# A change to a kernel

A Trainium2 kernel in raw Bass. Each change is traced through the code before it is run; then its result is given, and at the end why.

## The inputs

From the reference program:

~~~python
D_MODEL = 4096
BATCH = 1
SEQ = 256
DEPTH = 2
HEAD_DIM = 128
GRID_W = 64
Q_BLOCK = 128
NORM_EPS = 1e-6
NEG_INF = -1e30
A_HEADS = 16
A_KV_HEADS = 4
ROPE_THETA = 10000.0
B_HEADS = 16
NA_ROWS_MAX = 8
NA_COLS = 16
C_HEADS = 32
C_KV_HEADS = 8
C_WINDOW = 128
A_Q = A_HEADS * HEAD_DIM
A_KV = A_KV_HEADS * HEAD_DIM
B_W = B_HEADS * HEAD_DIM
AB_WIDTH = A_Q + B_W
AB_IN = A_Q + 2 * A_KV + 3 * B_W + AB_WIDTH
C_Q = C_HEADS * HEAD_DIM
C_KV = C_KV_HEADS * HEAD_DIM
C_IN = C_Q + 2 * C_KV + C_Q
N_EVEN = (DEPTH + 1) // 2
N_ODD = DEPTH // 2
kernel_name = "hybrid_gqa_natten_swa_gated_encoder"
_drawn_inputs = setup_inputs
def setup_inputs(seed: int = 0) -> dict:
    key = jax.random.key(seed)
    ks = jax.random.split(key, 12)
    f32 = jnp.float32
    x = jax.random.normal(ks[0], (BATCH, SEQ, D_MODEL), f32)
    norm_w = 1.0 + 0.02 * jax.random.normal(ks[1], (DEPTH, D_MODEL), f32)
    w_in_ab = jax.random.normal(ks[2], (N_EVEN, D_MODEL, AB_IN), f32) * D_MODEL ** -0.5
    w_out_ab = jax.random.normal(ks[3], (N_EVEN, AB_WIDTH, D_MODEL), f32) * AB_WIDTH ** -0.5
    q_norm_a = 1.0 + 0.02 * jax.random.normal(ks[4], (N_EVEN, HEAD_DIM), f32)
    k_norm_a = 1.0 + 0.02 * jax.random.normal(ks[5], (N_EVEN, HEAD_DIM), f32)
    rpb_b = 0.1 * jax.random.normal(ks[6], (N_EVEN, B_HEADS, 2 * NA_ROWS_MAX - 1, 2 * NA_COLS - 1), f32)
    w_in_c = jax.random.normal(ks[7], (N_ODD, D_MODEL, C_IN), f32) * D_MODEL ** -0.5
    w_out_c = jax.random.normal(ks[8], (N_ODD, C_Q, D_MODEL), f32) * C_Q ** -0.5
    sink_c = 0.5 * jax.random.normal(ks[9], (N_ODD, C_HEADS), f32)
    final_norm_w = 1.0 + 0.02 * jax.random.normal(ks[10], (D_MODEL,), f32)
    return {"x": x, "norm_w": norm_w, "w_in_ab": w_in_ab, "w_out_ab": w_out_ab,
            "q_norm_a": q_norm_a, "k_norm_a": k_norm_a, "rpb_b": rpb_b,
            "w_in_c": w_in_c, "w_out_c": w_out_c, "sink_c": sink_c,
            "final_norm_w": final_norm_w}
def setup_inputs(seed=0):
    import zlib
    import numpy as np
    out = dict(_drawn_inputs(seed))
    spreads = {}
    factors = {'norm_w': 8.0,
     'q_norm_a': 8.0,
     'k_norm_a': 8.0,
     'rpb_b': 7.11,
     'sink_c': 5.417,
     'final_norm_w': 2.852}
    for name, (base, spread) in spreads.items():
        noise = np.random.default_rng([zlib.crc32(name.encode()), seed]).standard_normal(out[name].shape)
        drawn = base * np.exp(spread * noise) if base else spread * noise
        out[name] = __import__('jax').numpy.asarray(drawn.astype(out[name].dtype))
    for name, factor in factors.items():
        out[name] = (out[name] * factor).astype(out[name].dtype)
    return out
~~~

## The kernel

This version passes the check below. Parts that the changes do not touch are left out, as marked.

~~~python
from contextlib import ExitStack
import numpy as np
import concourse.bass as bass
from concourse import mybir
ALU = mybir.AluOpType
ACT = mybir.ActivationFunctionType
AX_X = mybir.AxisListType.X
F32 = mybir.dt.float32
F32R = mybir.dt.float32r
P = 128
SEQ = 256
TT = SEQ // P
DM = 4096
KC = DM // P
HD = 128
GRP = 512
HB = GRP // HD
EPS = 1e-6
SCALE = float(HD) ** -0.5
# ... lines 20 to 23 left out
A_HEADS, A_KV_HEADS, B_HEADS, C_HEADS, C_KV_HEADS = 16, 4, 16, 32, 8
# ... lines 25 to 27 left out
A_K = A_HEADS * HD
A_V = A_K + A_KV_HEADS * HD
# ... lines 30 to 33 left out
C_Q = 0
C_K = C_HEADS * HD
C_V = C_K + C_KV_HEADS * HD
C_GATE = C_V + C_KV_HEADS * HD
NB = KC
LATE = 2
EARLY = KC // 2 - LATE
BLOCKS = ([(0, c) for c in range(EARLY)] + [(1, c) for c in range(EARLY)]
          + [(0, EARLY + c) for c in range(LATE)] + [(1, EARLY + c) for c in range(LATE)])
DONE0 = BLOCKS.index((0, KC // 2 - 1)) + 1
# ... lines 44 to 51 stand in the diff
QB = 32
NQ = P // QB
HEAD_X = 3 * TT
TURN_X = TT * HB
BOTH_TURNS = ((0, 0, 2, 5), (1, 3, 6, 9))
K_NORM_TURN, K_TURN = (0, 5, 7, 10), (0, 0, 2, 5)
A_TURN, C_TURN = (1, 25, 28, 31), (1, 24, 28, 31)
K_ROPE_AT, Q_ROPE_AT = (0, 1, 2, 3, 4), (17, 18, 19, 23, 24)
SP_LEAD = 5
HEAD_STEP = 1
HEAD_GAP = 6
BIAS_AT = range(4, 28, HEAD_GAP)
TO_PROBS, TO_TURN, TO_FETCH, TO_HI, TO_PT, TO_PV, TO_Y, TO_REST = 1, 2, 4, 6, 7, 7, 8, 9
# ... lines 65 to 70 stand in the diff
class Pair:
    def __init__(self, w, cols, out, side, before, batch=None, x_batch=None, v=None):
        self.w, self.cols, self.out, self.side, self.before = w, cols, out, side, before
        self.batch0, self.x_batch0, self.v0 = batch, x_batch, v
        self.turns = BOTH_TURNS if side in ("qk", "h") else ()
        if side in ("k_norm", "k"):
            self.turns += (K_NORM_TURN if side == "k_norm" else K_TURN,)
        if out == "qg":
            self.turns += (A_TURN if w == "in_ab" else C_TURN,)
        self.x_uses = len(self.turns)
        self.second_uses = sum(turn[0] for turn in self.turns)
        self.blocks = IN_TURN if out == "qg" else BLOCKS
        self.done0 = self.blocks.index((0, KC // 2 - 1)) + 1
    def at(self, i):
        self.i = i
        self.n = self.n0 + self.n_step * i
# ... lines 87 to 94 left out
def plan():
    g = GRP
# ... lines 97 to 102 left out
    loops = [
        (1, [Pair("in_ab", ((A_K, 0), (A_V, 0)), "kv", "none", None)]),
# ... lines 105 to 117 left out
        (1, [Pair("out_c", out_cols(0), "x2", "C", "qg", batch=15)]),
        (2, [Pair("out_c", out_cols(1), "x2", "none", "x2")]),
        (1, [Pair("out_c", out_cols(3), "x2", "none", "x2")]),
    ]
    n = x = second = 0
    for rounds, pairs in loops:
        x_step, second_step = sum(p.x_uses for p in pairs), sum(p.second_uses for p in pairs)
        at_x, at_second = x, second
        for k, p in enumerate(pairs):
            p.n0, p.n_step, p.x00, p.x_step = n + k, len(pairs), at_x, x_step
            p.last = False
# ... lines 129 to 134 left out
    loops[-1][1][0].last = True
    return loops
PLAN = plan()
ATTN_PAIRS = {p.batch0: p for _, pairs in PLAN for p in pairs if p.batch0 is not None}
H_FIRST_X = next(p.x00 for _, pairs in PLAN for p in pairs if p.side == "h")
X1_FIRST = next(p.n0 for _, pairs in PLAN for p in pairs if p.out == "x1")
X2_FIRST = next(p.n0 for _, pairs in PLAN for p in pairs if p.out == "x2")
# ... lines 142 to 154 left out
def turns_at(p, b, stage, lead=0):
    return [(m, turn[0]) for m, turn in enumerate(p.turns) if turn[stage] + lead == b]
def rope_at(p, b):
    if p.side == "k_norm" and b in K_ROPE_AT:
        return K_ROPE_AT.index(b), True
    if p.out == "qg" and p.w == "in_ab" and b in Q_ROPE_AT:
        return Q_ROPE_AT.index(b), False
    return None
def ahead(p, b):
    if p.last and b + AHEAD >= NB:
        return None
    return p.n * NB + b + AHEAD, (b + AHEAD) % RING
# ... lines 167 to 170 left out
def build(nc, x, x_cols, w_in_ab, w_out_ab, w_in_c, w_out_c, norm_cols, q_norm, k_norm, final_w, bias_b, sinks,
          cos_c, sin_c, neg_dist_c, slopes_c, out):
    weights = {"in_ab": w_in_ab, "out_ab": w_out_ab, "in_c": w_in_c, "out_c": w_out_c}
# ... lines 174 to 179 left out
    with ExitStack() as ctx:
# ... lines 181 to 191 left out
        h_hi, h_at = place("h_hi", [P, KC, SEQ], F32R)
        h_lo, _ = place("h_lo", [P, KC, SEQ], F32R)
        y_hi, y_at = place("y_hi", [P, KC, SEQ], F32R)
        y_lo, _ = place("y_lo", [P, KC, SEQ], F32R)
        raw, _ = place("raw", [P, RING, 2, GRP], F32)
        w_hi, _ = place("w_hi", [P, RING, 2, GRP], F32R)
        w_lo, _ = place("w_lo", [P, RING, 2, GRP], F32R)
        za, _ = place("za", [P, TT, GRP], F32)
        zb, _ = place("zb", [P, TT, GRP], F32)
# ... lines 201 to 204 left out
        v_hi, _ = place("v_hi", [P, TT, GRP], F32R)
        v_lo, _ = place("v_lo", [P, TT, GRP], F32R)
# ... lines 207 to 213 left out
        norm_w, _ = place("norm_w", [P, 2, KC], F32)
# ... lines 215 to 233 left out
        xT, _ = place("xT", [P, KC, SEQ], F32, at=y_at)
        x_in, _ = place("x_in", [P, TT, DM], F32, at=y_at + KC * SEQ * 4)
        spin, _ = place("spin", [P, GRP], F32R, at=p_at)
        x_fin, _ = place("x_fin", [P, TT, DM], F32, at=h_at)
        fin_w, _ = place("fin_w", [P, DM], F32, at=h_at + TT * DM * 4)
        swap, _ = place("swap", [P, TT, GRP], F32, at=q_at)
# ... lines 240 to 245 left out
        rope_swap, _ = place("rope_swap", [P, TT, GRP], F32, at=y_at + (KC - HB) * SEQ * 4)
# ... lines 247 to 251 left out
        proj = [[ctx.enter_context(nc.psum_tensor(f"proj{g}{t}", [P, GRP], F32)) for t in range(TT)]
                for g in range(2)]
        sc_ps = ctx.enter_context(nc.psum_tensor("sc_ps", [P, TT, SEQ], F32))
        o_ps = ctx.enter_context(nc.psum_tensor("o_ps", [P, SEQ], F32))
        flat = lambda tile: tile[:].rearrange("p a x r -> p (a x r)")
        by_tokens = lambda ap: ap.rearrange("p q t r -> p t q r")
        gateT = by_tokens(head_land[:, :, 2 * TT:])
        q_of = lambda tile, i, t: tile[:, t * HB + i]
        def k_of(tile, kv):
            heads = tile[:].rearrange("p (t h) n -> p t h n", t=TT)
            return heads[:, :, kv] if isinstance(kv, int) else \
                heads[:, :, bass.ds(kv, 1)].rearrange("p t a n -> p t (a n)")
        def sem(name):
            return ctx.enter_context(nc.semaphore(name))
        x_loaded = [sem(f"x_loaded{k}") for k in range(DM // GRP)]
        xT_loaded = [sem(f"xT_loaded{k}") for k in range(len(XT_PIECES))]
        half_loaded = [sem("half_loaded0"), sem("half_loaded1")]
        norm_loaded = sem("norm_loaded")
        tables_loaded = sem("tables_loaded")
        raw_loaded = [sem(f"raw_loaded{k}") for k in range(RING)]
        bias_loaded = sem("bias_loaded")
        dist_loaded = sem("dist_loaded")
        res_loaded = [sem("res_loaded0"), sem("res_loaded1")]
        x1_stored = [sem("x1_stored0"), sem("x1_stored1")]
        fin_loaded = sem("fin_loaded")
        out_stored = sem("out_stored")
        hi_ready = sem("hi_ready")
        lo_ready = sem("lo_ready")
        block_done = sem("block_done")
        last_tile = sem("last_tile")
        drained = [sem("drained0"), sem("drained1")]
        spin_set = sem("spin_set")
        half_w_hi = sem("half_w_hi")
        half_w_lo = sem("half_w_lo")
        half_h_hi = sem("half_h_hi")
        half_h_lo = sem("half_h_lo")
        first_hi = sem("first_hi")
        first_split = sem("first_split")
# ... lines 290 to 326 left out
                return (za, zb)[k], (k_stage, h_stage)[k], None, None
            if p.side == "qk":
                return (za, zb)[k], (q_stage, k_stage)[k], (qT_hi, kT_hi)[k], (qT_lo, kT_lo)[k]
            return za, (k_stage, q_stage)[k], (kT_hi, qT_hi)[k], (kT_lo, qT_lo)[k]
        block = ctx.enter_context(nc.Block())
        @block.sync
        def _(sp):
            def load_x(k):
                cols = slice(k * GRP, (k + 1) * GRP)
                sp.dma_start(x_in[:, :, cols], x_rows[:, :, cols]).then_inc(x_loaded[k], 16)
# ... lines 337 to 345 stand in the diff
                sp.dma_start(norm_bc[:, 0], q_norm.partition_broadcast(P)).then_inc(tables_loaded, 16)
                sp.dma_start(norm_bc[:, 1], k_norm.partition_broadcast(P)).then_inc(tables_loaded, 16)
                sp.dma_start(sink[:], sinks.partition_broadcast(P)).then_inc(tables_loaded, 16)
                sp.dma_start(slope[:], slopes_c).then_inc(tables_loaded, 16)
            def load_bias(p, i):
                head = (p.batch - 4) * HB + i
                sp.wait_ge(maxima, maxima_after("B", p.batch * HB + i - 1))
                src = bias_b[bass.ds(head, 1)].rearrange("a (t p) k -> p (a t) k", p=P)
                sp.dma_start(bias[:], src).then_inc(bias_loaded, 16)
            def put_turn(p, m, k):
                sp.wait_ge(turned, p.x0 + m + 1)
                _, stage, _, _ = turn_tiles(p, k)
                for q in range(NQ):
                    rows = slice(q * QB, (q + 1) * QB)
                    sp.dma_start(group_turn[k, :, :, q].rearrange("j a n -> a j n"),
                                 stage[rows].rearrange("p j x r -> p j (x r)")).then_inc(turn_out[k], 16)
            def put_head(p, i):
                sp.wait_ge(head_turned, p.batch * HB + i + 1)
                for q in range(NQ):
                    rows = slice(q * QB, (q + 1) * QB)
                    sp.dma_start(head_turn[:, :, q].rearrange("j a n -> a j n"),
                                 head_stage[rows].rearrange("p j x r -> p j (x r)")).then_inc(head_out, 16)
            def body(p):
                w = weights[p.w]
                for b, (g, c) in enumerate(p.blocks):
                    if isinstance(p.n, int) and p.n * NB + b < RING:
                        pass
                    else:
# ... lines 374 to 385 stand in the diff
                            load_x((b - X_AT[0]) // 2)
                        if b == 17:
                            load_tables()
                    if p.side == "B" and b in BIAS_AT:
                        load_bias(p, BIAS_AT.index(b))
                    for m, k in turns_at(p, b, 1, SP_LEAD):
                        put_turn(p, m, k)
                    if p.side in ("A", "B", "C"):
                        i = head_at(p, b, TO_TURN + SP_LEAD)
                        if i is not None:
                            put_head(p, i)
                    if p.side == "h" and p.batch0 is None:
                        if b in (8, 10):
                            k = (b - 8) // 2
                            sp.wait_ge(drained[k], 2 * p.n)
                            first = (p.x_batch0 + p.i) * 2 * GRP + k * GRP
                            sp.dma_start(x1_rows[:, :, bass.ds(first, GRP)], (za, zb)[k][:]) \
                                .then_inc(x1_stored[k], 16)
                        if b in (14, 18) and p.out == "x1":
# ... lines 405 to 410 left out
                                sp.wait_ge(x1_stored[1], 16 * (p.n - X1_FIRST))
                            sp.dma_start((za, zb)[k][:], x_rows[:, :, bass.ds(p.cols[k][0] + p.cols[k][1] * p.i, GRP)]) \
                                .then_inc(res_loaded[k], 16)
                    if p.n0 == X1_FIRST and b in (10, 30):
                        k = (b - 10) // 20
                        if k == 0:
                            sp.wait_ge(turned, p.x0)
                        else:
                            sp.wait_ge(head_turned, 8 * HB)
                        sp.dma_start((za, zb)[k][:], x_rows[:, :, k * GRP:(k + 1) * GRP]).then_inc(res_loaded[k], 16)
# ... lines 421 to 437 stand in the diff
                cols = slice(first, last_col)
                sp.wait_ge(scaled_act, k + 1)
                sp.dma_start(out_rows[:, 0, cols], x_fin[:, 0, cols]).then_inc(out_stored, 16)
            for k, (first, last_col) in enumerate(OUT_PIECES):
                cols = slice(first, last_col)
                if k % 2 == 0:
                    sp.wait_ge(scaled, k // 2 + 1)
                else:
                    sp.wait_ge(scaled_act, len(OUT_PIECES) + k // 2 + 1)
                sp.dma_start(out_rows[:, 1, cols], x_fin[:, 1, cols]).then_inc(out_stored, 16)
            sp.wait_ge(out_stored, 16 * TT * len(OUT_PIECES))
        @block.gpsimd
        def _(pool):
            nc.gpsimd.memset(minus_half[:], -0.5).then_inc(minus_half_set, 1)
            pool.wait_ge(minus_half_set, 1)
            for n, (dst, cols) in enumerate([(rms, slice(0, TT))] + [(head_rms, slice(0, TT * HB))] * 5
                                            + [(rms, slice(0, TT)), (rms, slice(0, 1)), (rms, slice(1, 2))]):
                pool.wait_ge(var_ready, n + 1)
                nc.gpsimd.tensor_tensor(dst[:, cols], var[:, cols], minus_half[:, cols], ALU.pow) \
                    .then_inc(pow_done, 1)
        @block.scalar
        def _(act):
# ... lines 460 to 472 stand in the diff
                        act.wait_ge(xT_loaded[k], 16)
                for j in range(2):
                    k = 2 * m + j
                    last = nc.scalar.activation(h_hi[:, k], xT[:, k], ACT.Copy, scale=norm_w[:, 0, k:k + 1])
                last.then_inc(first_hi, 1)
            def split_hi_at(p, b):
                m = ahead(p, b)
                if m is None:
                    return
# ... lines 482 to 488 stand in the diff
                act.wait_ge(block_done, n * NB + (p.done0 if g == 0 else NB))
                for t in range(TT):
                    src, scale = proj[g][t], rms[:, t:t + 1]
                    if (g, out) in ((0, "vg"), (1, "kv")):
                        nc.scalar.activation(v_hi[:, t], src[:], ACT.Copy, scale=scale).then_inc(v_hi_ready, 1)
                    elif g == 1 and out in ("qg", "vg"):
                        nc.scalar.activation(zb[:, t], src[:], ACT.Silu, scale=scale).then_inc(drained[g], 1)
                    else:
                        nc.scalar.activation((za, zb)[g][:, t], src[:], ACT.Copy, scale=scale).then_inc(drained[g], 1)
# ... lines 498 to 507 stand in the diff
                        _, _, hi, _ = turn_tiles(p, k)
                        act.wait_ge(turn_in, 16 * (p.x0 + m + 1))
                        if p.side == "h":
                            for j in range(HB):
                                c = (p.x_batch0 + p.i) * 8 + k * HB + j
                                last = nc.scalar.activation(
                                    h_hi[:, bass.ds(c, 1)].rearrange("p a (t q r) -> p (a t) q r", t=TT, q=NQ),
                                    by_tokens(landing[:, :, j::HB]), ACT.Copy, scale=norm_w[:, 1, bass.ds(c, 1)])
                        else:
                            last = nc.scalar.activation(hi[:].rearrange("p x (q r) -> p x q r", q=NQ),
                                                        landing[:].rearrange("p q x r -> p x q r"), ACT.Copy)
                        last.then_inc(x_hi, 1)
                    split_hi_at(p, b)
                    if p.n0 == 0 and b + FIRST_AHEAD < KC // 2:
                        first_x(b + FIRST_AHEAD)
                    if b == 0 and p.before not in (None, "x1", "x2"):
                        drain(p, 1, p.before, p.n - 1)
                    if b == p.done0 and p.out not in ("x1", "x2"):
                        if p.n0 == 0:
                            act.wait_ge(pow_done, 1)
                        if p.n0 == X1_FIRST + 4:
# ... lines 529 to 541 left out
            def attend(p, b):
                i = head_at(p, b, TO_PROBS)
                if i is not None:
                    h = p.batch * HB + i
                    act.wait_ge(maxima, maxima_after(p.side, h))
                    for t in range(TT):
                        scale = {"A": q_scale[:, t * HB + i:t * HB + i + 1], "B": 1.0, "C": SCALE}[p.side]
                        last = nc.scalar.activation(probs[:, t], sc_ps[:, t], ACT.Exp, bias=exp_bias[:, t:t + 1],
                                                    scale=scale, accum_out=sums[:, t:t + 1])
                    if p.side == "C":
                        last = nc.scalar.activation(sink_term[:], exp_bias[:], ACT.Exp, bias=sink[:, bass.ds(h - 32, 1)])
                    last.then_inc(probs_ready, 1)
                if head_at(p, b, TO_PROBS) == 0 and p.side in ("A", "C"):
# ... lines 555 to 557 left out
                    cols = bass.ds(kv_head(p) * HD, HD)
                    nc.scalar.activation(pick_hi[:], v_hi[:, :, cols].bitcast(F32), ACT.Copy).then_inc(v_picked, 1)
                    nc.scalar.activation(pick_lo[:], v_lo[:, :, cols].bitcast(F32), ACT.Copy).then_inc(v_picked, 1)
# ... lines 561 to 567 left out
                if i is not None:
                    h = p.batch * HB + i
                    act.wait_ge(head_in, 16 * (h + 1))
                    nc.scalar.activation(headT_hi[:, :, :2 * TT], head_land[:, :, :2 * TT], ACT.Copy) \
                        .then_inc(pt_hi_ready, 1)
                i = head_at(p, b, TO_Y)
                if i is not None:
# ... lines 575 to 577 left out
                    nc.scalar.activation(y_hi[:, bass.ds(row, 1)].rearrange("p a n -> p (a n)"), y[:], ACT.Copy) \
                        .then_inc(y_hi_ready, 1)
            walk(act, body)
            for t in range(TT):
                act.wait_ge(pow_done, 8 + t)
                act.wait_ge(x2_steps, END_STEPS + 2 * t + 2)
                for first, last_col in (OUT_PIECES, OUT_PIECES[1::2])[t]:
                    cols = slice(first, last_col)
                    nc.scalar.activation(x_fin[:, t, cols], x_fin[:, t, cols], ACT.Copy, scale=rms[:, t:t + 1]) \
                        .then_inc(scaled_act, 1)
        @block.vector
        def _(dve):
            def split_lo(p, b):
                m = ahead(p, b)
                if m is None:
                    return
                n, slot = m
                dve.wait_ge(hi_ready, n + 1)
                nc.vector.tensor_tensor(w_lo[:, slot], raw[:, slot], w_hi[:, slot].bitcast(F32), ALU.subtract) \
                    .then_inc(lo_ready, 1)
                dve.wait_ge(lo_ready, n + 1)
            def first_x(m):
                dve.wait_ge(first_hi, m + 1)
                for j in range(2):
                    k = 2 * m + j
# ... lines 603 to 616 stand in the diff
                    dve.wait_ge(v_hi_ready, TT * p.v + t + 1)
                    nc.vector.scalar_tensor_tensor(v_lo[:, t], proj[g][t][:], rms[:, t:t + 1], v_hi[:, t].bitcast(F32),
# ... lines 619 to 629 stand in the diff
                    cols = slice(m * GRP, (m + 1) * GRP)
                    dve.wait_ge(x_loaded[m], 16)
                    for t in range(TT):
                        last = nc.vector.tensor_tensor_reduce(swap[:, t], x_in[:, t, cols], x_in[:, t, cols], 1.0, 0.0,
                                                              ALU.mult, ALU.add, sq_cols[:, t, m:m + 1])
                    last.then_inc(squared, 1)
                if b == SQUARES_AT[-1] + 1:
                    dve.wait_ge(squared, 8)
                    nc.vector.tensor_reduce(sq_sum[:], sq_cols[:], AX_X, ALU.add).then_inc(squared, 1)
                    dve.wait_ge(squared, 9)
                    nc.vector.tensor_scalar(var[:, 0:TT], sq_sum[:], 1.0 / DM, EPS, ALU.mult, ALU.add).then_inc(var_ready, 1)
                if b == SQUARES_AT[-1] + 2:
                    nc.vector.tensor_scalar(neg_sink[:], sink[:], -1.0, None, ALU.mult)
                    nc.vector.memset(sq_sum[:], 0.0).then_inc(summed, 1)
                if b == 26:
                    dve.wait_ge(tables_loaded, 16 * 8)
                    halves = lambda ap: ap.rearrange("p (h q e) -> p h q e", h=2, q=2)
                    for cos, sin, w in ((cos_q, sin_q, norm_bc[:, 0]), (cos_k, sin_k, norm_bc[:, 1])):
                        for t in range(TT):
                            nc.vector.tensor_tensor(cos[:, t], cos[:, t], w, ALU.mult).then_inc(tables_made, 1)
                            for q in range(2):
                                s = halves(sin[:, t])[:, :, q]
                                last = nc.vector.tensor_tensor(s, s, halves(w)[:, :, 1 - q], ALU.mult)
                            last.then_inc(tables_made, 1)
            def rope(p, part, for_k):
# ... lines 655 to 658 left out
                if part == 0:
# ... lines 660 to 664 left out
                    nc.vector.tensor_tensor(rope_swap[:], za[:], za[:], ALU.mult).then_inc(roped, 1)
                if part == 1:
# ... lines 667 to 670 left out
                    nc.vector.tensor_scalar(var[:], head_sum[:], 1.0 / HD, EPS, ALU.mult, ALU.add).then_inc(var_ready, 1)
                if part == 2:
                    for t in range(TT):
                        for q in range(2):
                            sines = sin[:, t].rearrange("p (f q e) -> p f q e", f=2, q=2)[:, :, q]
                            nc.vector.tensor_tensor(
                                rope_swap[:, t].rearrange("p (h f q e) -> p h f q e", h=HB, f=2, q=2)[:, :, :, q],
                                za[:, t].rearrange("p (h f q e) -> p h f q e", h=HB, f=2, q=2)[:, :, :, 1 - q],
                                sines.unsqueeze(1).to_broadcast([P, HB, 2, HD // 4]), ALU.mult).then_inc(roped, 1)
                if part == 3:
                    dve.wait_ge(roped, s + 6)
                    for t in range(TT):
                        last = nc.vector.tensor_tensor(za[:, t].rearrange("p (h d) -> p h d", h=HB),
                                                       za[:, t].rearrange("p (h d) -> p h d", h=HB),
                                                       cos[:, t].unsqueeze(1).to_broadcast([P, HB, HD]), ALU.mult)
                    last.then_inc(roped, 1)
                if part == 4:
# ... lines 688 to 691 left out
                    if for_k:
                        nc.vector.tensor_tensor(heads, heads, head_rms[:].unsqueeze(2).to_broadcast([P, TT * HB, HD]),
                                                ALU.mult).then_inc(roped, 1)
                    else:
                        nc.vector.tensor_scalar(q_scale[:], head_rms[:], SCALE, None, ALU.mult).then_inc(roped, 1)
            def attend(p, b):
                i = head_at(p, b, TO_PROBS)
                if i is not None:
# ... lines 700 to 702 left out
                    if p.side == "B":
                        dve.wait_ge(bias_loaded, 16 * ((p.batch - 4) * HB + i + 1))
                        nc.vector.scalar_tensor_tensor(sc_ps[:], sc_ps[:], SCALE, bias[:], ALU.mult, ALU.add) \
                            .then_inc(maxima, 1)
                        dve.wait_ge(maxima, m + 1)
                    if p.side == "C":
                        nc.vector.scalar_tensor_tensor(sc_ps[:], dist[:], slope[:, bass.ds(h - 32, 1)], sc_ps[:],
                                                       ALU.mult, ALU.add).then_inc(maxima, 1)
                        dve.wait_ge(maxima, m + 1)
                    dst = exp_bias if p.side == "B" else neg_max
                    nc.vector.tensor_reduce(dst[:], sc_ps[:], AX_X, ALU.max, negate=True).then_inc(maxima, 1)
                    if p.side == "A":
                        dve.wait_ge(maxima, m + 1)
                        scales = q_scale[:].rearrange("p (t h) -> p t h", t=TT)[:, :, i]
                        nc.vector.tensor_tensor(exp_bias[:], neg_max[:], scales, ALU.mult).then_inc(maxima, 1)
                    if p.side == "C":
                        dve.wait_ge(maxima, m + 2)
                        nc.vector.tensor_scalar(exp_bias[:], neg_max[:], SCALE, neg_sink[:, bass.ds(h - 32, 1)],
                                                ALU.mult, ALU.min).then_inc(maxima, 1)
                i = head_at(p, b, TO_PT)
                if i is not None:
                    h = p.batch * HB + i
                    dve.wait_ge(pt_hi_ready, h + 1)
                    nc.vector.tensor_tensor(headT_lo[:, :, :2 * TT], head_land[:, :, :2 * TT], headT_hi[:, :, :2 * TT].bitcast(F32),
                                            ALU.subtract) \
                        .then_inc(pt_split, 1)
                i = head_at(p, b, TO_Y)
                if i is not None:
                    h = p.batch * HB + i
                    dve.wait_ge(pv_done, h + 1)
                    nc.vector.tensor_tensor(y[:].rearrange("p (t q r) -> p t q r", t=TT, q=NQ),
                                            o_ps[:].rearrange("p (t q r) -> p t q r", t=TT, q=NQ), gateT, ALU.mult) \
                        .then_inc(y_made, 1)
                i = head_at(p, b, TO_TURN)
                if i is not None:
# ... lines 738 to 748 left out
                    for t in range(TT):
                        z = zb[:, t, i * HD:(i + 1) * HD]
                        last = nc.vector.tensor_scalar(z, z, inv_sum[:, t:t + 1], None, ALU.mult)
                    last.then_inc(gate_scaled, 1)
# ... lines 753 to 755 left out
            def finish_y(p, b):
                i = head_at(p, b, TO_REST)
                if i is not None:
# ... lines 759 to 761 left out
                    by_row = lambda tile: tile[:, bass.ds(row, 1)].rearrange("p a n -> p (a n)")
                    nc.vector.tensor_tensor(by_row(y_lo), y[:], by_row(y_hi).bitcast(F32), ALU.subtract) \
                        .then_inc(y_split, 1)
            def turn(p, k):
# ... lines 766 to 768 left out
                elif p.side == "A":
                    dve.wait_ge(roped, ROPE_STEPS * (p.batch + 3))
                elif p.out == "qg" and k == 1:
# ... lines 772 to 776 left out
            def split_turn(p, m, k):
                _, _, hi, lo = turn_tiles(p, k)
                dve.wait_ge(x_hi, p.x0 + m + 1)
                if p.side == "h":
                    for j in range(HB):
                        c = (p.x_batch0 + p.i) * 8 + k * HB + j
                        for t in range(TT):
                            chunk = lambda tile: tile[:, bass.ds(c, 1), t * P:(t + 1) * P] \
                                .rearrange("p a (q r) -> p (a q) r", q=NQ)
                            last = nc.vector.scalar_tensor_tensor(chunk(h_lo), landing[:, :, t * HB + j],
                                                                  norm_w[:, 1, bass.ds(c, 1)], chunk(h_hi).bitcast(F32),
                                                                  ALU.mult, ALU.subtract)
                else:
                    rows = lambda tile: tile[:].rearrange("p x (q r) -> p x q r", q=NQ)
                    last = nc.vector.tensor_tensor(rows(lo), landing[:].rearrange("p q x r -> p x q r"),
                                                   rows(hi).bitcast(F32), ALU.subtract)
                last.then_inc(x_split, 1)
            def add_x1(g, n):
                dve.wait_ge(block_done, n * NB + (DONE0 if g == 0 else NB))
# ... lines 796 to 799 left out
            def square_x1(p, g):
# ... lines 801 to 804 left out
                for t in range(TT):
                    last = nc.vector.tensor_tensor_reduce(swap[:, t], z[:, t], z[:, t], 1.0, 0.0, ALU.mult, ALU.add,
                                                          sq_part[:, t:t + 1])
                last.then_inc(summed, 1)
                dve.wait_ge(summed, s + 1)
                nc.vector.tensor_tensor(sq_sum[:], sq_sum[:], sq_part[:], ALU.add).then_inc(summed, 1)
            def add_x2(p, g, n, groups):
                s = 4 * (2 * (n - X2_FIRST) + g)
                first = groups * GRP
                cols = bass.ds(first, GRP)
                dve.wait_ge(block_done, n * NB + (DONE0 if g == 0 else NB))
                if not isinstance(s, int) or s:
                    dve.wait_ge(x2_steps, s)
                for t in range(TT):
                    nc.vector.tensor_tensor(za[:, t], proj[g][t][:], x_fin[:, t, cols], ALU.add).then_inc(drained[g], 1)
                dve.wait_ge(drained[g], 2 * (n + 1))
                for t in range(TT):
                    last = nc.vector.tensor_tensor_reduce(swap[:, t], za[:, t], za[:, t], 1.0, 0.0, ALU.mult, ALU.add,
                                                          sq_part[:, t:t + 1])
                last.then_inc(x2_steps, 1)
                dve.wait_ge(x2_steps, s + 1)
                nc.vector.tensor_tensor(sq_sum[:], sq_sum[:], sq_part[:], ALU.add).then_inc(x2_steps, 1)
                for t in range(TT):
                    nc.vector.tensor_tensor(x_fin[:, t, cols], za[:, t], fin_w[:, cols], ALU.mult).then_inc(x2_steps, 1)
            def body(p):
                for b in range(NB):
# ... lines 831 to 842 left out
                    if p.n0 == 0:
                        if b + FIRST_AHEAD < KC // 2:
                            first_x(b + FIRST_AHEAD)
                        first_squares(b)
                    if b == 0 and p.before == "kv":
                        drain_v(p, 1, p.n - 1)
                    if b == p.done0 and p.out == "vg":
                        drain_v(p, 0, p.n)
                    if b == 0 and p.before == "x1":
                        add_x1(1, p.n - 1)
                    if b == 0 and p.before == "x2":
                        add_x2(p, 1, p.n - 1, (p.n - 1 - X2_FIRST) * 2 + 1)
# ... lines 855 to 862 stand in the diff
                            square_x1(p, (b - 1) // 2)
                        if p.out == "kv" and b == 10:
                            dve.wait_ge(summed, 4 * 4 + 1)
                            nc.vector.tensor_scalar(var[:, 0:TT], sq_sum[:], 1.0 / DM, EPS, ALU.mult, ALU.add) \
                                .then_inc(var_ready, 1)
# ... lines 868 to 873 stand in the diff
                for g in range(2):
                    cols = slice((6 + g) * GRP, (7 + g) * GRP)
                    dve.wait_ge(last_tile, 2 * t + g + 1)
                    nc.vector.tensor_tensor(za[:, g], proj[g][t][:], x_fin[:, t, cols], ALU.add) \
                        .then_inc(end_added, 1)
                    dve.wait_ge(end_added, 2 * t + g + 1)
                    nc.vector.tensor_tensor_reduce(swap[:, g], za[:, g], za[:, g], 1.0, 0.0, ALU.mult, ALU.add,
                                                   sq_part[:, one]).then_inc(end_squared, 1)
                    if g == 0:
                        nc.vector.tensor_tensor(x_fin[:, t, cols], za[:, g], fin_w[:, cols], ALU.mult) \
# ... lines 884 to 888 left out
                nc.vector.tensor_scalar(var[:, one], sq_sum[:, one], 1.0 / DM, EPS, ALU.mult, ALU.add) \
                    .then_inc(var_ready, 1)
                nc.vector.tensor_tensor(x_fin[:, t, cols], za[:, 1], fin_w[:, cols], ALU.mult).then_inc(x2_steps, 1)
            dve.wait_ge(pow_done, 9)
            dve.wait_ge(x2_steps, END_STEPS + 4)
            for first, last_col in OUT_PIECES[0::2]:
                cols = slice(first, last_col)
                nc.vector.tensor_scalar(x_fin[:, 1, cols], x_fin[:, 1, cols], rms[:, 1:2], None, ALU.mult) \
                    .then_inc(scaled, 1)
        @block.tensor
        def _(pe):
            def three_passes(dst, hi, lo, r_hi, r_lo, start, stop):
                nc.tensor.matmul(dst, hi, r_hi, start=start, stop=False)
                nc.tensor.matmul(dst, hi, r_lo, start=False, stop=False)
                return nc.tensor.matmul(dst, lo, r_hi, start=False, stop=stop)
# ... lines 904 to 922 stand in the diff
                hi, lo = (y_hi, y_lo) if p.w in ("out_ab", "out_c") else (h_hi, h_lo)
                slot = b % RING
                pe.wait_ge(lo_ready, p.n * NB + b + 1)
                if c == 0 and p.n0 > 0:
                    pe.wait_ge(drained[g], 2 * p.n)
                if p.n0 == 0 and g == 0:
                    pe.wait_ge(first_split, c + 1)
                if p.n0 == X1_FIRST + 4 and g == 0:
                    pe.wait_ge(x_split, H_FIRST_X + c // 2 + 1)
                if p.n0 in (X1_FIRST, X2_FIRST) and g == 0:
                    first = 0 if p.n0 == X1_FIRST else 32
                    pe.wait_ge(y_split, first + 2 * c + 2)
                for j, t in [(j, t) for j in range(2) for t in range(TT)]:
# ... lines 936 to 938 left out
                    toks = slice(t * P, (t + 1) * P)
                    last = three_passes(proj[g][t][:], hi[:, k, toks], lo[:, k, toks], w_hi[:, slot, j],
                                        w_lo[:, slot, j], k == 0, k == KC - 1)
                last.then_inc(block_done, 1)
            def last_blocks(p):
                for t in range(TT):
                    toks = slice(t * P, (t + 1) * P)
                    for b in range(END, NB):
                        g, c = BLOCKS[b]
                        if t == 0:
                            pe.wait_ge(lo_ready, p.n * NB + b + 1)
                        for j in range(2):
                            k = 2 * c + j
                            last = three_passes(proj[g][t][:], y_hi[:, k, toks], y_lo[:, k, toks], w_hi[:, b % RING, j],
                                                w_lo[:, b % RING, j], False, k == KC - 1)
                        if c == KC // 2 - 1:
                            last.then_inc(last_tile, 1)
            def attend(p, b):
                kv = kv_head(p)
                i = head_at(p, b, 0)
                if i is not None:
# ... lines 960 to 965 left out
                    for t in range(TT):
                        last = three_passes(sc_ps[:, t].rearrange("p (t n) -> p t n", t=TT), q_of(qT_hi, i, t),
                                            q_of(qT_lo, i, t), k_hi, k_lo, True, True)
                    last.then_inc(scored, 1)
            def values(p, b):
                i = head_at(p, b, TO_PV)
                if i is not None:
# ... lines 973 to 976 left out
                    if p.side == "B":
                        cols, hi, lo = slice(i * HD, (i + 1) * HD), v_hi, v_lo
                    else:
                        cols, hi, lo = slice(0, HD), pick_hi, pick_lo
                        if i == 0:
                            pe.wait_ge(v_picked, 2 * (p.batch + 1 - (0 if p.side == "A" else 4)))
                    for kt in range(TT):
                        keys = [by_tokens(tile[:, :, kt:2 * TT:TT]) for tile in (headT_hi, headT_lo)]
                        last = three_passes(o_ps[:].rearrange("p (t q r) -> p t q r", t=TT, q=NQ), hi[:, kt, cols],
                                            lo[:, kt, cols], keys[0], keys[1], kt == 0, kt == TT - 1)
                    last.then_inc(pv_done, 1)
            def body(p):
# ... lines 989 to 996 stand in the diff
                    else:
                        product(p, b)
            walk(pe, body)
def constants():
    pos = np.arange(SEQ)
    half, quarter = HD // 2, HD // 4
    inv = np.exp(-np.log(10000.0) * np.arange(0, half, 2, dtype=np.float64) / half)
    cos = np.zeros((SEQ, HD))
    sin = np.zeros((SEQ, HD))
    for h, coord in enumerate((pos // GRID_W, pos % GRID_W)):
# ... lines 1007 to 1032 left out
def kernel(**inputs):
# ... lines 1034 to 1036 left out
    arrays = {
        "x": a["x"][0],
        "x_cols": a["x"][0].reshape(SEQ, KC, P).transpose(2, 1, 0),
        "w_in_ab": a["w_in_ab"][0],
# ... lines 1041 to 1043 left out
        "norm_cols": a["norm_w"].reshape(2, KC, P).transpose(2, 0, 1),
# ... lines 1045 to 1060 left out
~~~

## The check

Each version is built for the chip and then run in the instruction-level simulator with its race detector on. The run must end, and the outputs must be finite and agree with the reference within bounds. A version can fail by a data race, a semaphore race, a deadlock, NaN or inf, wrong values, a read of memory that it has not written, or a refusal by the build. The simulator fills memory that was never written with NaN and refuses most reads of bytes that still belong to an earlier tile.

## Change 1, to the kernel above

~~~diff
--- before.py
+++ after.py
@@ -44,8 +44,8 @@
 IN_TURN = [(g, c) for g in range(2) for c in range(KC // 2)]
 RING = 4
 AHEAD = 2
-XT_PIECES = ((0, 1), (1, 2), (2, 4), (4, 6), (6, 8), (8, 12), (12, 16), (16, 20), (20, 24), (24, 28), (28, KC))
-XT_AT = {0: (5,), 2: (6,), 4: (7,), 6: (8,), 8: (9,), 10: (10,)}
+XT_PIECES = ((0, 1), (1, 2), (2, 3), (3, 4), (4, 6), (6, 8), (8, 12), (12, 16), (16, 20), (20, 24), (24, 28), (28, KC))
+XT_AT = {0: (6,), 2: (7,), 4: (8,), 6: (9,), 8: (10,), 10: (11,)}
 X_AT = range(10, 26, 2)
 SQUARES_AT = range(13, 29, 2)
 SPINS = 9
@@ -65,6 +65,7 @@
 FIRST_AHEAD = 2
 OUT_PIECES = ((0, GRP), (GRP, 2 * GRP), (2 * GRP, 4 * GRP), (4 * GRP, 6 * GRP), (6 * GRP, DM))
 END = NB - RING
+FIN_AT = (10, 13, 16, 19)
 def head_at(p, b, offset):
     i, rest = divmod(b - offset - HEAD_STEP, HEAD_GAP)
     return i if rest == 0 and 0 <= i < HB else None
@@ -337,9 +338,13 @@
             def load_xT(k):
                 first, last_k = XT_PIECES[k]
                 sp.dma_start(xT[:, first:last_k], x_cols[:, first:last_k]).then_inc(xT_loaded[k], 16)
+            sp.dma_start(norm_w[:], norm_cols).then_inc(norm_loaded, 16)
             load_xT(0)
-            sp.dma_start(norm_w[:], norm_cols).then_inc(norm_loaded, 16)
             load_xT(1)
+            for j in range(2):
+                load_xT(2 + j)
+                sp.dma_start(raw[:, 1, j], w_in_ab[(2 + j) * P:(3 + j) * P, A_K:A_K + GRP]) \
+                    .then_inc(half_loaded[j], 16)
             def load_tables():
                 for k, src in enumerate((cos_c, sin_c, cos_c, sin_c)):
                     sp.dma_start(table[:, k], src).then_inc(tables_loaded, 16)
@@ -374,12 +379,13 @@
                         sp.wait_ge(lo_ready, p.n * NB + b - RING + 1)
                     col, step = p.cols[g]
                     src = w[c * 2 * P:(c + 1) * 2 * P, bass.ds(col + step * p.i, GRP)]
-                    if not (p.n0 == 0 and b == 0):
+                    if p.n0 == 0 and b in (2, 3):
+                        sp.wait_ge(half_loaded[1], 16 * (b - 1))
+                        load_xT(b + 2)
+                    if not (p.n0 == 0 and b < 2):
                         sp.dma_start(raw[:, b % RING], src.rearrange("(j p) n -> p j n", p=P)) \
                             .then_inc(raw_loaded[b % RING], 16)
                     if p.n0 == 0:
-                        if b in (1, 2, 3):
-                            load_xT(b + 1)
                         for k in XT_AT.get(b - 4, ()):
                             load_xT(k)
                         if b in X_AT:
@@ -421,17 +427,16 @@
                     if p.side == "k" and p.batch0 is None and p.n0 == ATTN_PAIRS[8].n0 - 1 and b == 10:
                         sp.wait_ge(maxima, maxima_after("B", 2 * A_HEADS - 1))
                         sp.dma_start(dist[:], neg_dist_c).then_inc(dist_loaded, 16)
-                    if p.n0 == X2_FIRST and b >= 8 and b % 2 == 0:
-                        if b == 8:
+                    if p.out == "x2" and b in FIN_AT:
+                        k = FIN_AT.index(b)
+                        if p.n0 == X2_FIRST and k == 0:
                             sp.wait_ge(block_done, X2_FIRST * NB)
                             sp.wait_ge(x1_stored[0], 16 * 4)
                             sp.wait_ge(x1_stored[1], 16 * 4)
-                        m = (b - 8) // 2
-                        if m < 4:
-                            cols = slice(m * 2 * GRP, (m + 1) * 2 * GRP)
+                        cols = bass.ds(p.cols[k % 2][0] + p.cols[k % 2][1] * p.i, GRP)
+                        if k < 2:
                             sp.dma_start(x_fin[:, :, cols], x1_rows[:, :, cols]).then_inc(fin_loaded, 16)
-                        elif m < 8:
-                            cols = slice((m - 4) * 2 * GRP, (m - 3) * 2 * GRP)
+                        else:
                             sp.dma_start(fin_w[:, cols], final_w[cols].partition_broadcast(P)).then_inc(fin_loaded, 16)
             walk(sp, body)
             for k, (first, last_col) in enumerate(OUT_PIECES):
@@ -460,13 +465,14 @@
             for j in range(2):
                 nc.scalar.dma_start(raw[:, 0, j], w_in_ab[j * P:(j + 1) * P, A_K:A_K + GRP]) \
                     .then_inc(half_loaded[j], 16)
-            def split_hi_first():
-                for j, done in enumerate((half_w_hi, hi_ready)):
-                    act.wait_ge(xT_loaded[j], 16)
-                    nc.scalar.activation(h_hi[:, j], xT[:, j], ACT.Copy, scale=norm_w[:, 0, j:j + 1]) \
+            def split_hi_first(m):
+                for j in range(2):
+                    k = 2 * m + j
+                    act.wait_ge(xT_loaded[k], 16)
+                    nc.scalar.activation(h_hi[:, k], xT[:, k], ACT.Copy, scale=norm_w[:, 0, k:k + 1]) \
                         .then_inc((half_h_hi, first_hi)[j], 1)
-                    act.wait_ge(half_loaded[j], 16)
-                    nc.scalar.activation(w_hi[:, 0, j], raw[:, 0, j], ACT.Copy).then_inc(done, 1)
+                    act.wait_ge(half_loaded[j], 16 * (m + 1))
+                    nc.scalar.activation(w_hi[:, m, j], raw[:, m, j], ACT.Copy).then_inc((half_w_hi, hi_ready)[j], 1)
             def first_x(m):
                 for k, (first, last_k) in enumerate(XT_PIECES):
                     if first == 2 * m:
@@ -482,7 +488,7 @@
                 n, slot = m
                 if not (isinstance(n, int) and n < RING):
                     act.wait_ge(block_done, n - RING + 1)
-                act.wait_ge(raw_loaded[slot], 16 * (p.n * (NB // RING) + (b + AHEAD) // RING + (slot > 0)))
+                act.wait_ge(raw_loaded[slot], 16 * (p.n * (NB // RING) + (b + AHEAD) // RING + (slot > 1)))
                 nc.scalar.activation(w_hi[:, slot], raw[:, slot], ACT.Copy).then_inc(hi_ready, 1)
                 act.wait_ge(hi_ready, n + 1)
             def drain(p, g, out, n):
@@ -498,10 +504,8 @@
             act.wait_ge(minus_half_set, 1)
             nc.scalar.activation(warm[:], minus_half[:, 0:1], ACT.Copy)
             act.wait_ge(norm_loaded, 16)
-            split_hi_first()
-            first_x(1)
-            act.wait_ge(raw_loaded[1], 16)
-            nc.scalar.activation(w_hi[:, 1], raw[:, 1], ACT.Copy).then_inc(hi_ready, 1)
+            split_hi_first(0)
+            split_hi_first(1)
             def body(p):
                 for b in range(NB):
                     for m, k in turns_at(p, b, 3):
@@ -603,14 +607,15 @@
                     last = nc.vector.scalar_tensor_tensor(h_lo[:, k], xT[:, k], norm_w[:, 0, k:k + 1],
                                                           h_hi[:, k].bitcast(F32), ALU.mult, ALU.subtract)
                 last.then_inc(first_split, 1)
-            def split_lo_first():
+            def split_lo_first(m):
                 for j in range(2):
-                    dve.wait_ge((half_h_hi, first_hi)[j], 1)
-                    nc.vector.scalar_tensor_tensor(h_lo[:, j], xT[:, j], norm_w[:, 0, j:j + 1],
-                                                   h_hi[:, j].bitcast(F32), ALU.mult, ALU.subtract) \
+                    k = 2 * m + j
+                    dve.wait_ge((half_h_hi, first_hi)[j], m + 1)
+                    nc.vector.scalar_tensor_tensor(h_lo[:, k], xT[:, k], norm_w[:, 0, k:k + 1],
+                                                   h_hi[:, k].bitcast(F32), ALU.mult, ALU.subtract) \
                         .then_inc((half_h_lo, first_split)[j], 1)
-                    dve.wait_ge((half_w_hi, hi_ready)[j], 1)
-                    nc.vector.tensor_tensor(w_lo[:, 0, j], raw[:, 0, j], w_hi[:, 0, j].bitcast(F32), ALU.subtract) \
+                    dve.wait_ge((half_w_hi, hi_ready)[j], m + 1)
+                    nc.vector.tensor_tensor(w_lo[:, m, j], raw[:, m, j], w_hi[:, m, j].bitcast(F32), ALU.subtract) \
                         .then_inc((half_w_lo, lo_ready)[j], 1)
             def drain_v(p, g, n):
                 for t in range(TT):
@@ -619,11 +624,8 @@
                                                    ALU.mult, ALU.subtract).then_inc(drained[g], 1)
             nc.vector.memset(spin[:].bitcast(F32), 0.0).then_inc(spin_set, 1)
             dve.wait_ge(norm_loaded, 16)
-            split_lo_first()
-            first_x(1)
-            dve.wait_ge(hi_ready, 2)
-            nc.vector.tensor_tensor(w_lo[:, 1], raw[:, 1], w_hi[:, 1].bitcast(F32), ALU.subtract) \
-                .then_inc(lo_ready, 1)
+            split_lo_first(0)
+            split_lo_first(1)
             def first_squares(b):
                 if b in SQUARES_AT:
                     m = (b - SQUARES_AT[0]) // 2
@@ -855,8 +857,7 @@
                     if b == p.done0 and p.out == "x1":
                         add_x1(0, p.n)
                     if b == p.done0 and p.out == "x2" and not p.last:
-                        if p.n0 == X2_FIRST:
-                            dve.wait_ge(fin_loaded, 16 * 8)
+                        dve.wait_ge(fin_loaded, 16 * 4 * (p.n - X2_FIRST + 1))
                         add_x2(p, 0, p.n, (p.n - X2_FIRST) * 2)
                     if p.side == "h":
                         if b in (1, 3):
@@ -868,6 +869,7 @@
                         if p.out == "kv" and b == 12:
                             nc.vector.memset(sq_sum[:], 0.0).then_inc(summed, 1)
             walk(dve, body)
+            dve.wait_ge(fin_loaded, 16 * 4 * 4)
             dve.wait_ge(x2_steps, END_STEPS)
             for t in range(TT):
                 one = slice(t, t + 1)
@@ -904,19 +906,20 @@
             pe.wait_ge(spin_set, 1)
             for _ in range(SPINS):
                 nc.tensor.matmul(proj[1][1][:], spin[:, 0:P], spin[:], start=True, stop=True)
-            def first_block():
+            def first_blocks(m):
                 for j in range(2):
+                    k = 2 * m + j
                     tiles = [(proj[0][t][:], slice(t * P, (t + 1) * P)) for t in range(TT)]
-                    pe.wait_ge((half_h_hi, first_hi)[j], 1)
-                    pe.wait_ge((half_w_hi, hi_ready)[j], 1)
+                    pe.wait_ge((half_h_hi, first_hi)[j], m + 1)
+                    pe.wait_ge((half_w_hi, hi_ready)[j], m + 1)
                     for dst, toks in tiles:
-                        nc.tensor.matmul(dst, h_hi[:, j, toks], w_hi[:, 0, j], start=j == 0, stop=False)
-                    pe.wait_ge((half_h_lo, first_split)[j], 1)
+                        nc.tensor.matmul(dst, h_hi[:, k, toks], w_hi[:, m, j], start=k == 0, stop=False)
+                    pe.wait_ge((half_h_lo, first_split)[j], m + 1)
                     for dst, toks in tiles:
-                        nc.tensor.matmul(dst, h_lo[:, j, toks], w_hi[:, 0, j], start=False, stop=False)
-                    pe.wait_ge((half_w_lo, lo_ready)[j], 1)
+                        nc.tensor.matmul(dst, h_lo[:, k, toks], w_hi[:, m, j], start=False, stop=False)
+                    pe.wait_ge((half_w_lo, lo_ready)[j], m + 1)
                     for dst, toks in tiles:
-                        last = nc.tensor.matmul(dst, h_hi[:, j, toks], w_lo[:, 0, j], start=False, stop=False)
+                        last = nc.tensor.matmul(dst, h_hi[:, k, toks], w_lo[:, m, j], start=False, stop=False)
                 last.then_inc(block_done, 1)
             def product(p, b):
                 g, c = p.blocks[b]
@@ -989,8 +992,8 @@
                 for b in range(NB):
                     if p.side in ("A", "B", "C"):
                         attend(p, b)
-                    if p.n0 == 0 and b == 0:
-                        first_block()
+                    if p.n0 == 0 and b < 2:
+                        first_blocks(b)
                     elif p.last and b >= END:
                         if b == END:
                             last_blocks(p)
~~~

### Trace

1. Hunks in order.
- XT_PIECES grows to twelve pieces and XT_AT is renumbered. This touches `xT` and `xT_loaded`.
- FIN_AT = (10, 13, 16, 19) is new.
- SP preamble: `norm_w` moves first, and xT pieces 0 to 3 are loaded. Two half loads of `raw[:, 1, j]` increment `half_loaded[j]`.
- SP body: blocks 0 and 1 are not loaded there. At b = 2 and 3 there is a wait on `half_loaded[1]` and a load of xT piece b + 2.
- SP final loads: `x_fin` and `fin_w` are fetched per x2 pair, four DMAs each, on `fin_loaded`.
- ACT: `split_hi_first(m)` for m = 0, 1, and the `raw_loaded` count changes to `slot > 1`.
- DVE: `split_lo_first(m)` for m = 0, 1, a per-pair `fin_loaded` wait, and one after the walk.
- PE: `first_blocks(m)` for b = 0, 1, into proj[0][0] and proj[0][1].

2. xT pieces. Pieces 0 to 3 are single chunks 0 to 3. SP at b = 2 loads piece 4, (4, 6), and at b = 3 piece 5, (6, 8). XT_AT at b = 4, 6, ..., 14 loads pieces 6 to 11, the last being (28, 32). Every piece is loaded once. ACT's `first_x(2)` runs at b = 0 and finds `first == 2 * m` at piece 4, so chunks 4 and 5 are awaited on their own semaphore. `xT_loaded` is sized by `len(XT_PIECES)`, so index 11 exists.

3. `raw_loaded` counts. Slots 0 and 1 now have no first load on `raw_loaded`. Block 2 (b = 0, slot 2) waits for 16 * (0 + 0 + 1) = 16. Block 4 (slot 0) waits for 16 * (1 + 0), its first increment; block 5 (slot 1) also waits for 16, its first. Block 6 waits for 32, slot 2's second. Block 32, prefetched at b = 30 of pair 0, waits for 16 * 8 on slot 0: seven loads from blocks 4 to 28, then block 32 is the eighth. The counts match.

4. Counters of the first two blocks. `hi_ready` rises at (m, j = 1), to 1 and 2, so `split_hi_at` at block 2 reaches 3 and waits for 3. `first_hi` becomes 1 and 2, and DVE's `first_x(2)` waits for 3, given by ACT's `first_x(2)`. `first_split` becomes 1, 2, then 3, and PE's block 2 waits for c + 1 = 3. `lo_ready` and `block_done` also stand at 2 after block 1. PE starts accumulation only at k = 0, so block 1 adds to block 0 in both tiles. Each engine's half counters have a single incrementing engine, and all rise in its order.

5. Slot reuse. SP at block 5 waits `lo_ready >= 2`, given by the j = 1 subtraction of block 1. Its reads of `raw[:, 1, 1]` are finished, and those of half 0 came earlier in the same strict FIFO engine. `w_hi[:, 1]` is rewritten only after `block_done >= 2`. No conflict appears there.

6. Who increments `half_loaded`? The retained ACT lines are `nc.scalar.dma_start(raw[:, 0, j], ...)` with `.then_inc(half_loaded[j], 16)`. The new SP lines are `sp.dma_start(raw[:, 1, j], ...)` with `.then_inc(half_loaded[j], 16)`. For j = 0 there are therefore two DMAs on one semaphore, from two issuing engines. Is SP's held back until ACT's has landed? SP's preamble is norm_w, piece 0, piece 1, piece 2, `raw[:, 1, 0]`, piece 3, `raw[:, 1, 1]`, with no `wait_ge` among the printed lines. Nothing orders it behind ACT's loads.

7. The first wait on it. In `split_hi_first(0)` ACT runs `act.wait_ge(half_loaded[j], 16 * (m + 1))`, thus 16, and then reads `raw[:, 0, j]`. The value 16 can come from ACT's load alone, from SP's load alone, or from a mixture, such as 9 engine completions of one and 7 of the other. The Trainium skill's DMA page says just this: each participating SDMA engine posts its own +1, and two DMAs in flight sharing one semaphore can let a wait pass before the earlier one has fully landed. It also says that DMAs are not ordered across engines or queues. ACT's issue of its own load earlier in its program is issue order only. The `xT_loaded[j]` wait before it covers another DMA, so it does not close this.

8. The other waits on it. For m = 1 the value is 32, the sum of both, and is unambiguous. SP at b = 2 waits `half_loaded[1] >= 16`, again satisfiable by either. It guards only pacing of loads there, but it is the same ambiguous wait. At b = 3 it is 32. No wait can starve, since the total reaches 32.

9. `fin_loaded`. Four DMAs per pair and four x2 pairs (1 + 2 + 1) total 256, which the wait after the walk asks. Could a later pair's loads fill an earlier pair's 64? DVE waits at b = done0 = 30 (EARLY = 14, so (0, 15) has index 29). SP's b = 10 load in the next pair follows a wait for `lo_ready` at (n + 1) * 32 + 7, whose last split DVE issues in the next pair's b = 4, after the b = 30 wait passed. So those sets are ordered, and each wait asks for a whole set. The first overlay of `h` by `x_fin` keeps its `block_done` and `x1_stored` waits. The columns come from `p.cols`, whose helper `out_cols` is left out.

10. Weighing. Counts, slots, PSUM and the final loads close. The fault is step 7: a wait for 16 on `half_loaded[j]` that increments from two unordered DMAs can meet, with a possible read of `raw[:, 0, j]` still being written as its consequence. Plausible timing would deliver good values, since ACT's loads probably land first, so wrong numbers or NaN are less likely than a report from the race detector. The same defect might be labelled a data race on `raw`, but the semaphore itself is met first. The forecast is a semaphore race.

Verdict before the run: it fails with a semaphore race (chance of passing: 12 in 100).

### Result

The version failed with a semaphore race.

~~~text
SemaphoreRace: Activation (I-3166) waits for semaphore $120 half_loaded0 >= 16, which can be met by Activation (I-3158) (incremented it to 16) and also by SP (I-114) (incremented it to 32): on hardware the wait may pass after either.
~~~

## Trying a fix

Step 7 found it. `Activation (I-3166)` is the wait for 16 on `half_loaded0`; I-3158 is Activation's own load of `raw[:, 0, 0]`, and SP's I-114 is the new unordered load of `raw[:, 1, 0]`. `half_loaded[1]` has the same slip, including SP's wait for 16.

~~~diff
--- before.py
+++ after.py
@@ -267,5 +267,5 @@
         x_loaded = [sem(f"x_loaded{k}") for k in range(DM // GRP)]
         xT_loaded = [sem(f"xT_loaded{k}") for k in range(len(XT_PIECES))]
-        half_loaded = [sem("half_loaded0"), sem("half_loaded1")]
+        half_loaded = [sem(f"half_loaded{k}") for k in range(4)]
         norm_loaded = sem("norm_loaded")
         tables_loaded = sem("tables_loaded")
@@ -345,5 +345,5 @@
                 load_xT(2 + j)
                 sp.dma_start(raw[:, 1, j], w_in_ab[(2 + j) * P:(3 + j) * P, A_K:A_K + GRP]) \
-                    .then_inc(half_loaded[j], 16)
+                    .then_inc(half_loaded[2 + j], 16)
             def load_tables():
                 for k, src in enumerate((cos_c, sin_c, cos_c, sin_c)):
@@ -381,5 +381,5 @@
                     src = w[c * 2 * P:(c + 1) * 2 * P, bass.ds(col + step * p.i, GRP)]
                     if p.n0 == 0 and b in (2, 3):
-                        sp.wait_ge(half_loaded[1], 16 * (b - 1))
+                        sp.wait_ge(half_loaded[2 * b - 3], 16)
                         load_xT(b + 2)
                     if not (p.n0 == 0 and b < 2):
@@ -472,5 +472,5 @@
                     nc.scalar.activation(h_hi[:, k], xT[:, k], ACT.Copy, scale=norm_w[:, 0, k:k + 1]) \
                         .then_inc((half_h_hi, first_hi)[j], 1)
-                    act.wait_ge(half_loaded[j], 16 * (m + 1))
+                    act.wait_ge(half_loaded[2 * m + j], 16)
                     nc.scalar.activation(w_hi[:, m, j], raw[:, m, j], ACT.Copy).then_inc((half_w_hi, hi_ready)[j], 1)
             def first_x(m):
~~~

Each of the four half loads now has its own semaphore, raised once to 16, so every wait names one DMA. SP's waits at blocks 2 and 3 use indices 1 and 3, the second halves of blocks 0 and 1. The patch adds two semaphores, and left-out lines hide the full total. The other counts recount correctly. A second fault in the reworked `fin_loaded` or xT loads remains possible, but whole sets and single pieces are awaited there. Chance of passing: 87 in 100.

The patched version passed the check.

The run confirms that the two extra semaphores remove the race and that no second fault shows in the check; the patched version was not run on a chip. The patch cures the fault: every half load still starts where the change put it, no wait is added, and SP still paces its xT loads at blocks 2 and 3. It gives up only two more semaphores. The repairs of `half_loaded[0]` and `half_loaded[1]` were not tested apart.

## Why change 1 failed

The rule is on the Trainium skill's DMA page: where two DMAs in flight share a completion semaphore, a wait for less than their full sum can pass before the awaited DMA has fully landed. Before the change each `half_loaded[j]` had one DMA, so 16 could only mean that ACT's load of `raw[:, 0, j]` had landed.

A chip could be harmed too. The DMA page reports stale reads on trn2 from this sharing, and here `raw[:, 0, j]` could be converted before its bytes arrive. That outcome in this kernel was not run.

The trace in hindsight. The forecast was right. Steps 6 and 7 decided it. Recounted: blocks 2 and 4 to 6 wait for 16, 16, 16 and 32 on `raw_loaded`, block 32 for 128; `fin_loaded` totals 16 * 16 = 256; done0 is 30. Step 8's ambiguous SP wait on `half_loaded[1]` is not named in the message, but is repaired as well, and the patched version has neither ambiguity. Step 9 rested on the left-out `out_cols` for its columns; the patched version keeps those loads and passes, which settles them in the simulator. Step 10's remark that ACT's loads probably land first was a guess; the message bears it out in the simulator for `half_loaded0`, which Activation raised first and SP second, and no chip was run.

To carry over. When a change adds a second DMA to an existing completion semaphore, check whether anything orders the second DMA's issue behind the wait on the first, or behind the first DMA's completion; if neither holds, a wait for 16 does not say which load has landed, or that either has landed whole.
